# A change to a kernel

A Trainium2 kernel in Tile. Each change is traced through the code before it is run; then its result is given, and at the end why.

## The inputs

From the reference program:

~~~python
D_MODEL = 1024
BATCH = 1
SEQ = 128
DEPTH = 1
DEC_BATCH = 1
DEC_SEQ = 1024
PAST_LEN = 128
GRID_W = 64
NH_M = 4
DH_M = D_MODEL // NH_M
D_MLSTM = NH_M * DH_M
CHUNK = 64
N_Q = 8
N_KV = 2
G_Q = N_Q // N_KV
DH_A = 128
D_ATT_Q = N_Q * DH_A
D_ATT_KV = N_KV * DH_A
N_FREQ = DH_A // 4
ROPE_BASE = 10000.0
D_FF = 4 * D_MODEL
Q_BLOCK = 128
EPS = 1e-6
ALPHA = (2 * DEPTH) ** 0.25
BETA = (8 * DEPTH) ** -0.25
SPLITS = (D_MLSTM, D_MLSTM, D_MLSTM, D_MLSTM, 4 * NH_M, D_ATT_Q, D_ATT_KV, D_ATT_KV, D_MODEL, D_MODEL)
D_IN = sum(SPLITS)
kernel_name = 'hybrid_mlstm_gqa_dit_step'
_first_inputs = setup_inputs
_narrow_inputs = setup_inputs
~~~

The reference program's inputs, by name, type and shape:

~~~text
x_prompt: float32 [1, 128, 1024]
x_sample: float32 [1, 1024, 1024]
cache_k: float32 [1, 1, 128, 2, 128]
cache_v: float32 [1, 1, 128, 2, 128]
state_C: float32 [1, 1, 2, 4, 256, 256]
state_n: float32 [1, 1, 2, 4, 256]
state_m: float32 [1, 1, 2, 4]
c: float32 [1, 1024]
c_ctx: float32 [1024]
w_mod: float32 [1, 1024, 6144]
b_mod: float32 [1, 6144]
w_in: float32 [1, 1024, 7696]
b_gates: float32 [1, 16]
mlstm_norm_g: float32 [1, 1024]
q_norm_g: float32 [1, 128]
k_norm_g: float32 [1, 128]
w_bm: float32 [1, 1024, 1024]
w_ba: float32 [1, 1024, 1024]
w_out: float32 [1, 1024, 1024]
ln1_g: float32 [1, 1024]
ln1_b: float32 [1, 1024]
w_up: float32 [1, 1024, 4096]
w_down: float32 [1, 4096, 1024]
ln2_g: float32 [1, 1024]
ln2_b: float32 [1, 1024]
~~~

## The kernel

This version passes the check below. Parts that the changes do not touch are left out, as marked.

~~~python
from contextlib import ExitStack
import numpy as np
import concourse.bass as bass
import concourse.tile as tile
from concourse import mybir
from concourse._compat import with_exitstack
F32 = mybir.dt.float32
F32R = mybir.dt.float32r
AF = mybir.ActivationFunctionType
ALU = mybir.AluOpType
AX = mybir.AxisListType
D = 1024
KT = 8
NT = 9
NS = 8
TB = 384
NTB = 3
NH = 4
DH = 256
DFF = 4096
EPS = 1e-6
ALPHA = 2.0 ** 0.25
NEG = -1e30
RESERVE = 26.0
PRIME = 8
QM, KM, VM, OM, GT, QA, KA, VA, GM, GA = 0, 1024, 2048, 3072, 4096, 4112, 5136, 5392, 5648, 6672
@with_exitstack
def hybrid_step_kernel(
    ctx: ExitStack,
    tc: tile.TileContext,
    x_prompt, x_sample, cache_k, cache_v, state_C, state_n, state_m, c, c_ctx,
# ... lines 32 to 35 left out
):
    nc = tc.nc
    PSUM = bass.MemoryType.PSUM
    w_mod, w_in, w_bm, w_ba, w_out, w_up, w_down = (
        a[0] for a in (w_mod, w_in, w_bm, w_ba, w_out, w_up, w_down)
    )
    def pool(stack, name, bufs=1, **kw):
        return stack.enter_context(tc.tile_pool(name=name, bufs=bufs, reuse_waits="tile", **kw))
    def f(ap):
        return ap.bitcast(F32)
    cst = pool(ctx, "cst")
    tp = pool(ctx, "tp", 6)
    wp = pool(ctx, "wp", 4)
    rp = pool(ctx, "rp", 2)
    dr = pool(ctx, "dr", 1, space=bass.MemoryType.DRAM)
    def load(out, in_):
        nc.sync.dma_start(out=out, in_=in_)
    def store(out, in_):
        nc.sync.dma_start(out=out, in_=in_)
    def split(hi, lo, src):
        nc.scalar.activation(out=hi, in_=src, func=AF.Copy)
        nc.vector.tensor_tensor(out=lo, in0=src, in1=f(hi), op=ALU.subtract)
    def mm3(out, terms, start=True, stop=True):
        n = len(terms)
        for i, ((ah, al), (bh, bl)) in enumerate(terms):
            nc.tensor.matmul(out, lhsT=ah, rhs=bh, start=start and i == 0, stop=False)
            nc.tensor.matmul(out, lhsT=ah, rhs=bl, start=False, stop=False)
            nc.tensor.matmul(out, lhsT=al, rhs=bh, start=False, stop=stop and i == n - 1)
    def mm3g(out, terms, step, cost):
        n = len(terms)
        for i in range(0, n, step):
            mm3(out, terms[i:i + step], i == 0, i + step >= n)
            yield cost * step * 3
    def wslot(views, shape, wpool=None, tag="w"):
        raw = rp.tile([128, 1024], F32, tag="raw", name="raw")
        rv = raw[:].rearrange("p (k n) -> p k n", n=shape)
        for c0, ap in views:
            load(rv[:, :, c0:c0 + ap.shape[2]], ap)
        wpool = wpool or wp
        hi = wpool.tile([128, 1024], F32R, tag=tag + "h", name="wh")
        lo = wpool.tile([128, 1024], F32R, tag=tag + "l", name="wl")
        split(hi[:], lo[:], raw[:])
        return hi[:].rearrange("p (k n) -> p k n", n=shape), lo[:].rearrange("p (k n) -> p k n", n=shape)
    def kview(w):
        return w.rearrange("(k p) n -> p k n", p=128)
    def w_token(w, cols):
        v = kview(w)
        slots = []
        for q in range(4):
            views, c0 = [], 0
            for a, n in cols:
                views.append((c0, v[:, 2 * q:2 * q + 2, a:a + n]))
                c0 += n
            slots.append(wslot(views, 512))
        return [(slots[k // 2][0][:, k % 2, :], slots[k // 2][1][:, k % 2, :]) for k in range(KT)]
    def w_pair(w, a):
        v = kview(w)
        slots = [wslot([(0, v[:, 4 * q:4 * q + 4, a:a + 256])], 256) for q in range(2)]
        return [[(slots[k // 4][0][:, k % 4, 128 * m:128 * m + 128],
                  slots[k // 4][1][:, k % 4, 128 * m:128 * m + 128]) for k in range(KT)] for m in range(2)]
    def t_alloc():
        hi = tp.tile([128, KT, TB], F32R, tag="t", name="th")
        lo = tp.tile([128, KT, TB], F32R, tag="t", name="tl")
        return hi, lo
    def t_cols(t, k, s):
        o = (s % 3) * 128
        return t[0][:, k, o:o + 128], t[1][:, k, o:o + 128]
    ident = cst.tile([128, 128], F32, name="ident")
    sel = cst.tile([128, 2], F32, name="sel")
    mask = cst.tile([128, 2, 128], F32, name="mask")
    modT = cst.tile([128, 48, 2], F32, name="modT")
    sc1p = cst.tile([128, 8, 2], F32, name="sc1p")
    sc2p = cst.tile([128, 8, 2], F32, name="sc2p")
    bmT = cst.tile([128, 48], F32, name="bmT")
    silu = cst.tile([128, KT, 32], F32, name="silu")
    mg = cst.tile([128, 8], F32, name="mg")
    gq = cst.tile([128, 128], F32, name="gq")
    gk = cst.tile([128, 128], F32, name="gk")
    tmA = cst.tile([128, NT, 4, 4], F32, name="tmA")
    tmW = cst.tile([128, NT, 2, 4], F32, name="tmW")
    dec = cst.tile([128, 2, 4, NT], F32, name="dec")
    mhalf = cst.tile([128, 4], F32, name="mhalf")
    nc.gpsimd.memset(mhalf[:], -0.5)
    gmod = dr.tile([2, 2, 1024], F32, name="gmod")
    def mod_finish(n, ps, mmt, psx, tagx, brow, half=None):
# ... lines 121 to 124 left out
        if n // 2 in (2, 5):
            row = psx.tile([128, 512], F32, tag=tagx, name="modrow")
# ... lines 127 to 129 left out
        else:
            nb = w // 128
            b0 = a // 128
            mt = psx.tile([128, 4, 2], F32, tag=tagx, name="modt")
# ... lines 134 to 139 left out
    def xrow(s):
        return x_sample[0, 128 * s:128 * s + 128, :] if s < NS else x_prompt[0]
# ... lines 142 to 149 left out
    def gtile(shape=(128, 512)):
        return psg.tile(list(shape), F32, tag="g", name="g")
    def ttile(shape):
        return ps1.tile(list(shape), F32, tag="t", bufs=1, name="pt")
    def modulate(dst, s, srct, scp, sh0, tt):
        g = 0 if s < NS else 1
        for b in range(2):
            pt = tt([128, 4, 128])
            for j in range(4):
                k = 4 * b + j
                nc.tensor.transpose(pt[:, j, :], srct[:, k * 128:k * 128 + 128], ident[:])
            for j in range(4):
                k = 4 * b + j
                if b:
                    nc.scalar.activation(out=dst[:, k, :], in_=pt[:, j, :], func=AF.Identity,
                                         bias=modT[:, sh0 + k, g:g + 1], scale=scp[:, k, g:g + 1])
                else:
                    nc.vector.tensor_scalar(dst[:, k, :], pt[:, j, :], scp[:, k, g:g + 1],
                                            modT[:, sh0 + k, g:g + 1], ALU.mult, ALU.add)
    rot = [0]
    def ctile(shape):
        tag, bufs = (("kv", 2), ("t", 1), ("kv", 2))[rot[0] % 3]
        rot[0] += 1
        return ps1.tile(list(shape), F32, tag=tag, bufs=bufs, name="pc")
    kvd = [[dr.tile([128, 514], F32, name=f"kvd{h}_{s}") for s in range(NT)] for h in range(NH)]
    qd = [[dr.tile([128, 2, TB], F32, name=f"qd{h}_{b}") for b in range(NTB)] for h in range(NH)]
    hmd = [[dr.tile([128, 2, 128], F32, name=f"hmd{h}_{s}") for s in range(NT)] for h in range(NH)]
    ud = dr.tile([2, 2, 4, 1152], F32, name="ud")
    dd = dr.tile([2, 4, NT], F32, name="dd")
    qTd = [[dr.tile([128, 4, 128], F32, name=f"qTd{j}_{s}") for s in range(NT)] for j in range(2)]
    kTd = [dr.tile([128, 2, 128], F32, name=f"kTd{s}") for s in range(NT)]
    vd = [dr.tile([128, 256], F32, name=f"vd{s}") for s in range(NT)]
    gad = {nm: [[dr.tile([128, 2, TB], F32, name=f"{nm}{p}_{b}") for b in range(NTB)] for p in range(4)]
           for nm in ("om", "gm", "ga")}
    pad = [[dr.tile([128, 2, TB], F32, name=f"pa{p}_{b}") for b in range(NTB)] for p in range(4)]
    x1d = [dr.tile([128, D], F32, name=f"x1d{s}") for s in range(NT)]
    bsd = [[dr.tile([128, 2, 258], F32, name=f"bs{h}_{s}") for s in range(NS)] for h in range(NH)]
    C512, C384 = 0.2135, 0.16
    def proj_kv(h):
        w = w_token(w_in, [(KM + 256 * h, 256), (VM + 256 * h, 256)])
        yield 0
        for s in range(NT):
            g = gtile()
            yield from mm3g(g[:], [(t_cols(hT[s // 3], k, s), w[k]) for k in range(KT)], 2, C512)
            kv = stgs[-1].tile([128, 514], F32, tag="kv", name="kvs")
            nc.vector.tensor_copy(out=kv[:, 0:512], in_=g[:])
            nc.gpsimd.memset(kv[:, 512:513], 1.0)
            nc.gpsimd.memset(kv[:, 513:514], 0.0)
            store(kvd[h][s][:], kv[:])
    def proj_pair(a, dst):
        w = w_pair(w_in, a)
        yield 0
        for b in range(NTB):
            for m in range(2):
                g = gtile()
                yield from mm3g(g[:, 0:TB], [(w[m][k], (hT[b][0][:, k, :], hT[b][1][:, k, :])) for k in range(KT)], 2, C384)
                st = fmp.tile([128, TB], F32, tag="fm", name="fm")
                nc.vector.tensor_copy(out=st[:], in_=g[:, 0:TB])
                store(dst[b][:, m, :], st[:])
    def mod_late(n, half):
        a = 512 * n + 256 * half
        ps = gtile((128, 256))
        for q in range(2):
            raw = rp.tile([128, 1024], F32, tag="raw", name="raw")
# ... lines 214 to 219 left out
        if n // 2 in (2, 5):
            brow = stgs[-1].tile([128, 514], F32, tag="kv", name="brow")[0:2, 0:256]
            load(brow, b_mod[0, a:a + 256].partition_broadcast(2))
        mmt = stgs[-1].tile([128, 514], F32, tag="kv", name="mmt")[:, 0:256]
# ... lines 224 to 226 left out
        mod_finish(n, None, mmt, ps1, "t", brow, half)
    def run(gen):
        for _ in gen:
            pass
# ... lines 231 to 233 left out
    wgr = gwp.tile([128, KT, 16], F32, name="wgr")
    wgh = gwp.tile([128, KT, 4, 32], F32R, name="wgh")
    wgl = gwp.tile([128, KT, 4, 32], F32R, name="wgl")
    IG = gwp.tile([36, 1152], F32, name="IG")
    FF = gwp.tile([36, 1152], F32, name="FF")
    bg = gwp.tile([128, 1], F32, name="bg")
    m0 = gwp.tile([36, 1], F32, name="m0")
# ... lines 241 to 244 left out
    def gate_mm(g, b, ks, start, stop):
        mm3(g[:, 0:TB], [((wgh[:, k, :, :].rearrange("p g r -> p (g r)"), wgl[:, k, :, :].rearrange("p g r -> p (g r)")),
                          (hT[b][0][:, k, :], hT[b][1][:, k, :])) for k in ks], start, stop)
    with ExitStack() as s0:
        p0 = pool(s0, "p0", 1)
        cT = p0.tile([128, KT, 2], F32, name="cT")
        load(cT[:, :, 0:1], c.rearrange("b (p k) -> p k b", k=KT))
        load(cT[:, :, 1:2], c_ctx.rearrange("(p k o) -> p k o", k=KT, o=1))
        sg = p0.tile([128, KT, 2], F32, name="sg")
        nc.scalar.activation(out=sg[:], in_=cT[:], func=AF.Sigmoid)
        nc.vector.tensor_tensor(out=silu[:, :, 0:2], in0=cT[:], in1=sg[:], op=ALU.mult)
        bml = p0.tile([48, 128], F32, name="bml")
        def mod_load(n, q):
            ch = p0.tile([128, 4, 512], F32, tag="ch", bufs=4, name="ch")
            load(ch[:], wm[:, 4 * q:4 * q + 4, 512 * n:512 * n + 512])
            return ch
        def mod_mm(n, chs):
            ps = ps1.tile([128, 512], F32, tag="kv", bufs=2, name="pm")
            for q in range(2):
                for k in range(4):
                    nc.tensor.matmul(ps[32 * k:32 * k + 32, :], lhsT=silu[:, 4 * q + k, :], rhs=chs[q][:, k, :],
                                     start=q == 0, stop=q == 1)
            mmt = p0.tile([128, 4, 128], F32, tag="hf", bufs=2, name="mmt")[:].rearrange("p a b -> p (a b)")
            mod_finish(n, ps, mmt, ps1, "t", None)
# ... lines 269 to 274 left out
        for j, src in enumerate((0, 8, 4, 12)):
# ... lines 276 to 284 left out
        wz = p0.tile([128, D], F32, tag="xt", bufs=2, name="wz")[:].rearrange("p (k j r) -> p k j r", k=KT, j=4)
        nc.gpsimd.memset(wz, 0.0)
        for j, src in enumerate((0, 8, 4, 12)):
            nc.gpsimd.tensor_copy(out=wz[:, :, j, 0:4], in_=wgr[:, :, src:src + 4])
        split(wgh[:], wgl[:], wz)
        xT = p0.tile([128, 4, 1152], F32, name="xT")
        for s in range(NT):
            g = 0 if s < NS else 1
            o = (s % 3) * 128
            if s % 2:
                xt = p0.tile([128, D], F32, tag="xt", bufs=2, name="xt")
            else:
                xt = rp.tile([128, D], F32, tag="raw", name="xt")
# ... lines 298 to 302 left out
            hf = p0.tile([128, 4, 128], F32, tag="hf", bufs=2, name="hf")
# ... lines 304 to 317 left out
        go = ps1.tile([128, 2, 512], F32, tag="o", bufs=1, name="go")
        gs = ps1.tile([128, 512], F32, tag="s", bufs=1, name="gs")
# ... lines 320 to 326 left out
        for b in range(NTB):
            cuts = ((0, TB, 0),) if b < 2 else ((0, 256, 0), (256, TB, 1))
            for k in range(4, KT):
                hf = p0.tile([128, 4, 128], F32, tag="hf", bufs=2, name="hf")[:].rearrange("p a b -> p (a b)")
# ... lines 331 to 345 left out
    with ExitStack() as sg_:
        gp = pool(sg_, "gp", 1)
        T1 = gp.tile([36, 1152], F32, name="T1")
        BB = gp.tile([36, 1152], F32, name="BB")
        MM = gp.tile([36, 1152], F32, name="MM")
        MI = gp.tile([36, NT], F32, name="MI")
        K1 = gp.tile([128, 1152], F32, name="K1")
        K2 = gp.tile([64, 1152], F32, name="K2")
        UW = gp.tile([36, 2, 1152], F32, name="UW")
# ... lines 355 to 371 left out
        def cv(ap):
            return ap.rearrange("p (c t) -> p c t", t=128)
# ... lines 374 to 385 left out
        for d in range(2):
            store(o_m[0, 0, d].rearrange("(p o) -> p o", o=1), MM[32 * d:32 * d + 4, 1151:1152])
        def nat(dst, r, op):
            op(dst[r:r + 4, :], slice(0, 4), slice(0, 1152))
        def rows(src, dst, r0, op):
            op(dst[r0:r0 + 4], src[0:4, :])
            op(dst[r0 + 32:r0 + 36, 0:1024][:, ::-1], src[32:36, 0:1024])
            op(dst[r0 + 32:r0 + 36, 1024:1152][:, ::-1], src[32:36, 1024:1152])
        def ex(scale):
            return lambda o, i: nc.scalar.activation(out=o, in_=i, func=AF.Exp, scale=scale)
        nc.vector.tensor_tensor(out=cv(T1[:]), in0=cv(BB[:]), in1=MI[:].unsqueeze(2).to_broadcast([36, NT, 128]), op=ALU.add)
        rows(T1, UW[:, 1, :], 0, ex(1.0))
        decs = gp.tile([36, NT], F32, name="decs")
# ... lines 399 to 426 left out
    def mt(shape, tag, bufs=1, dt_=F32):
        return mp.tile(list(shape), dt_, tag=tag, bufs=bufs, name=tag)
    def load_kv(h, s):
        kv = mt([128, 514], "kvt", 2)
        load(kv[:], kvd[h][s][:])
        vh, vl = mt([128, 258], "vh", 2, F32R), mt([128, 258], "vl", 2, F32R)
        split(vh[:], vl[:], kv[:, 256:514])
        return kv, (vh, vl)
    def kv_update(kv, v, h, s, d):
        wk = mt([128, 256], "wk")
        nc.vector.tensor_scalar(wk[:], kv[:, 0:256], tmW[:, s, d, h:h + 1], None, ALU.mult)
        wh, wl = mt([128, 256], "wkh", 2, F32R), mt([128, 256], "wkl", 2, F32R)
        split(wh[:], wl[:], wk[:])
        out = []
        for m in range(2):
            ps = ps1.tile([128, 512], F32, tag="kv", bufs=2, name="kvp")
            sl = slice(128 * m, 128 * m + 128)
            mm3(ps[:, 0:258], [((wh[:, sl], wl[:, sl]), (v[0][:], v[1][:]))])
            out.append(ps)
        return out
    def load_state(dst, h, d):
        load(dst[:, :, 0:256], state_C[0, 0, d, h].rearrange("(k p) e -> p k e", p=128))
        load(dst[:, :, 256:257], state_n[0, 0, d, h].rearrange("(k p o) -> p k o", p=128, o=1))
        nc.gpsimd.memset(dst[:, :, 257:258], 0.0)
    def mlstm(h):
# ... lines 452 to 486 left out
        def finish_h(s, hs):
            pt = ttile([128, 2, 128])
            for m in range(2):
                nc.tensor.transpose(pt[:, m, :], hs[:, 128 * m:128 * m + 128], ident[:])
            ho = mt([128, 2, 128], "ho", 2)
            for m in range(2):
                nc.scalar.activation(out=ho[:, m, :], in_=pt[:, m, :], func=AF.Copy, scale=mg[:, 2 * h + m:2 * h + m + 1])
            store(hmd[h][s][:], ho[:])
# ... lines 495 to 497 left out
        for s in range(NT):
# ... lines 499 to 502 left out
            sp = ps1.tile([128, 512], F32, tag="s", bufs=1, name="sp")
# ... lines 504 to 528 left out
            op = ps1.tile([128, 2, 512], F32, tag="o", bufs=1, name="op")
# ... lines 530 to 569 left out
        yield 1
    def qk_prep(ps, nh, gain, s, dst, cache_out=None):
        n = nh * 128
        xq = mt([128, 4, 128], "xq", 4)
# ... lines 574 to 585 left out
        if s < NS:
# ... lines 587 to 597 left out
            nc.vector.tensor_tensor(out=xq, in0=xq, in1=tt, op=ALU.add)
        def fin():
            pt = ttile([128, 4, 128])
            for i in range(nh):
                nc.tensor.transpose(pt[:, i, :], xq[:, i, :], ident[:])
            qs = mt([128, 4, 128], "qs")
            nc.scalar.activation(out=qs[:, 0:nh, :], in_=pt[:, 0:nh, :], func=AF.Copy)
            store(dst, qs[:, 0:nh, :])
        return fin
    def tok_prep(cols, each):
        w = w_token(w_in, [(cols, 512)])
        yield 0
        fin = []
# ... lines 611 to 619 left out
    def proj_q(j):
        yield from tok_prep(QA + 512 * j, lambda g, s: qk_prep(g, 4, gq, s, qTd[j][s][:]))
    def kva(g, s):
        va = mt([128, 256], "va", 1)
        nc.scalar.activation(out=va[:], in_=g[:, 256:512], func=AF.Copy)
        store(vd[s][:], va[:])
        if s == NS:
            store(o_cv[0, 0].rearrange("t h d -> t (h d)"), va[:])
        return qk_prep(g, 2, gk, s, kTd[s][:], o_ck[0, 0] if s == NS else None)
    FT, FP = 9 * 24 * C512, 6 * 24 * C384
# ... lines 630 to 637 left out
        for nm, a in (("om", OM), ("gm", GM), ("ga", GA)):
# ... lines 639 to 666 left out
    def pull(t):
        while t > 0:
            x = next(fill, None)
            if x is None:
                return
            t -= x
            left[0] -= x
# ... lines 674 to 677 left out
        for _ in mlstm(h):
# ... lines 679 to 685 left out
    def at(shape, tag, bufs=1, dt_=F32):
        return ap_.tile(list(shape), dt_, tag=tag, bufs=bufs, name=tag)
    def t2(shape):
        return psg.tile(list(shape), F32, tag="g", name="t2")
    KH = at([128, 2, 1152], "kh", 1, F32R)
    KL = at([128, 2, 1152], "kl", 1, F32R)
    VH = at([128, NT, 256], "vh", 1, F32R)
    VL = at([128, NT, 256], "vl", 1, F32R)
    def prologue():
# ... lines 695 to 723 left out
        pkv.extend([wp.tile([128, 1024], F32R, tag="wh", name="pkh"), wp.tile([128, 1024], F32R, tag="wl", name="pkl")])
        split(pkv[0][:, 0:512], pkv[1][:, 0:512], pf[:, 0:512])
    pkv = []
    def gsplit(hi, lo, src):
        nc.gpsimd.tensor_copy(out=hi, in_=src)
        nc.gpsimd.tensor_tensor(out=lo, in0=src, in1=f(hi), op=ALU.subtract)
    def haT_out(hq, c0, pv):
        done_, n = 0, pv.shape[1]
        while done_ < n:
            b, o = divmod(c0 + done_, TB)
            w = min(n - done_, TB - o)
            split(haT[b][0][:, hq, o:o + w], haT[b][1][:, hq, o:o + w], pv[:, done_:done_ + w])
            done_ += w
    def load_q(hq, s0, n):
        q = at([128, 2, 128], "qf", 2)
        for i in range(n):
            load(q[:, i, :], qTd[hq // 4][s0 + i][:, hq % 4, :])
        return q
    qblk, pblk, pexp = {}, {}, {}
    units = [(b, hq, i) for b in range(4) for hq in range(8) for i in range(2)]
    def att_s(u):
# ... lines 745 to 751 left out
        sa = ps2.tile([128, 2, 512], F32, tag="sa", bufs=2, name="sa")
        sb = ps2.tile([128, 512], F32, tag="sb", bufs=1, name="sb")
# ... lines 754 to 757 left out
        nm = at([128, 2], "nm", 3)
        rs = at([128, 2], "rs", 3)
# ... lines 760 to 770 left out
    def att_t(u, g):
        b, hq, i = units[u]
        if i == 0:
            pblk[u // 2, g] = (at([128, 3, 256], "ph", 6, F32R), at([128, 3, 256], "pl", 6, F32R))
        hi, lo = pblk[u // 2, g]
        pt = t2([128, 3, 128])
        for k in range(3):
            kt = 3 * g + k
            nc.tensor.transpose(pt[:, k, :], pexp[u][:, kt * 128:kt * 128 + 128], ident[:])
        split(hi[:, :, i * 128:i * 128 + 128], lo[:, :, i * 128:i * 128 + 128], pt[:])
    def att_v(n):
        b, hq, _ = units[2 * n]
        j = hq // 4
        pv = ps2.tile([128, 512], F32, tag="v", bufs=1, name="pv")
        for kt in range(NT):
            hi, lo = pblk[n, kt // 3]
            sl = slice(128 * j, 128 * j + 128)
            mm3(pv[:, 0:256], [((VH[:, kt, sl], VL[:, kt, sl]), (hi[:, kt % 3, :], lo[:, kt % 3, :]))], kt == 0, kt == NT - 1)
            yield
        haT_out(hq, 256 * b, pv[:, 0:256])
        yield
    def att_prompt(j):
        raw = rp.tile([128, 1024], F32, tag="raw", name="pq")
        qf, pe = raw[:, 0:512], raw[:, 512:1024]
        load(qf, qTd[j][NS][:].rearrange("p h t -> p (h t)"))
        qh = wp.tile([128, 1024], F32R, tag="wh", name="pqh")[:, 0:512]
        ql = wp.tile([128, 1024], F32R, tag="wl", name="pql")[:, 0:512]
# ... lines 798 to 803 left out
        nm = at([128, 4], "pnm", 2)
        rs = at([128, 4], "prs", 2)
# ... lines 806 to 816 left out
        hi, lo = pkv[0][:, 512:1024], pkv[1][:, 512:1024]
# ... lines 818 to 824 left out
    def prompt_all():
        for j in range(2):
            yield from att_prompt(j)
    def step(gen, n):
        for _ in range(n):
            if gen is not None:
                next(gen, None)
# ... lines 832 to 838 left out
    haT.extend(t_alloc() for _ in range(NTB))
    pr = prompt_all()
    NU = len(units)
    gv = None
    for u in range(NU):
        last = u % 2
# ... lines 845 to 867 left out
    def dt_(shape, tag, bufs=1, ty=F32):
        return dp.tile(list(shape), ty, tag=tag, bufs=bufs, name=tag)
    def g3t(shape=(128, 512)):
        return ps3.tile(list(shape), F32, tag="g", name="g3")
    def t3(shape):
        return ps3t.tile(list(shape), F32, tag="t", name="t3")
    def resident(w, feature, qs=range(8)):
        v = kview(w)
        out = []
        for q in qs:
            wpl = wp if q < 4 else xw
            if feature:
                p, half = q // 2, q % 2
                out.append(wslot([(0, v[:, 4 * half:4 * half + 4, 256 * p:256 * p + 256])], 256, wpl))
            else:
                half, kq = q // 4, q % 4
                out.append(wslot([(0, v[:, 2 * kq:2 * kq + 2, 512 * half:512 * half + 512])], 512, wpl))
        return out
    def feat(ws, m, k):
        hi, lo = ws[2 * (m // 2) + k // 4]
        c0 = 128 * (m % 2)
        return hi[:, k % 4, c0:c0 + 128], lo[:, k % 4, c0:c0 + 128]
    def make_hmo(b, t, hs=range(NH)):
        for h in hs:
            om = dt_([128, 2, TB], "m", 8)
            hm = dt_([128, 2, TB], "m", 8)
            load(om[:], gad["om"][h][b][:])
            for i in range(3):
                load(hm[:, :, 128 * i:128 * i + 128], hmd[h][3 * b + i][:])
            nc.scalar.activation(out=om[:], in_=om[:], func=AF.Sigmoid)
            nc.vector.tensor_tensor(out=om[:], in0=om[:], in1=hm[:], op=ALU.mult)
            split(t[0][:, 2 * h:2 * h + 2, :], t[1][:, 2 * h:2 * h + 2, :], om[:])
    def x_alloc():
        return (t2x.tile([128, KT, TB], F32R, tag="x", name="xh"), t2x.tile([128, KT, TB], F32R, tag="x", name="xl"))
# ... lines 902 to 918 left out
    for b in range(NTB):
        mg_ = mrg[b]
        for p in range(4):
# ... lines 922 to 932 left out
            if b + 1 < NTB:
                make_hmo(b + 1, hmo[b + 1], (p,))
    def ln_stats(st, mk):
        mv = mk([128, 2], "bmv", 2)
        nc.vector.bn_aggr(out=mv[:], in_=st[:].rearrange("p a b -> p (a b)"))
        rs = mk([128, 1], "brs", 2)
        nc.gpsimd.tensor_scalar(rs[:], mv[:, 1:2], EPS, None, ALU.add)
        nc.gpsimd.tensor_tensor(out=rs[:], in0=rs[:], in1=mhalf[:, 0:1], op=ALU.pow)
        return mv, rs
    def layer_norm(y, mk, gain, bias):
        st = mk([128, 2, 6], "bst", 2)
        for i in range(2):
            nc.vector.bn_stats(out=st[:, i, :], in_=y[:, 512 * i:512 * i + 512])
        mv, rs = ln_stats(st, mk)
        nc.vector.tensor_scalar(y, y, mv[:, 0:1], rs[:], ALU.subtract, ALU.mult)
        nc.gpsimd.tensor_tensor(out=y, in0=y, in1=gain, op=ALU.mult)
        nc.vector.tensor_tensor(out=y, in0=y, in1=bias, op=ALU.add)
    x1s = []
    def modulate2(s):
        if s % 3 == 0:
            h2T.append(t_alloc())
        hf = dt_([128, KT, 128], "m", 8)
        modulate(hf, s, x1s[s], sc2p, 24, t3)
        o = (s % 3) * 128
        split(h2T[s // 3][0][:, :, o:o + 128], h2T[s // 3][1][:, :, o:o + 128], hf[:])
    wo = resident(w_out, False)
    l1g = dt_([128, D], "m", 8)
    l1b = dt_([128, D], "m", 8)
    g1t = dt_([128, D], "m", 8)
    load(l1g[:], ln1_g[0].partition_broadcast(128))
    load(l1b[:], ln1_b[0].partition_broadcast(128))
    h2T = []
    for s in range(NT):
        if s in (0, NS):
            load(g1t[:], gmod[0, 0 if s < NS else 1, :].partition_broadcast(128))
        xt = dt_([128, D], "m", 8)
        load(xt[:], xrow(s))
        for half in range(2):
            g = g3t()
            terms = []
            for k in range(KT):
                hi, lo = wo[4 * half + k // 2]
                terms.append((t_cols(mrg[s // 3], k, s), (hi[:, k % 2, :], lo[:, k % 2, :])))
            mm3(g[:], terms)
            cs = slice(512 * half, 512 * half + 512)
            yt = dt_([128, 512], "m", 8)
            nc.vector.tensor_tensor(out=yt[:], in0=g[:], in1=g1t[:, cs], op=ALU.mult)
            nc.vector.scalar_tensor_tensor(out=xt[:, cs], in0=xt[:, cs], scalar=ALPHA, in1=yt[:], op0=ALU.mult, op1=ALU.add)
        layer_norm(xt[:], dt_, l1g[:], l1b[:])
        store(x1d[s][:], xt[:])
        x1s.append(xt)
        if s:
            modulate2(s - 1)
    st3.close()
    st4 = ctx.enter_context(ExitStack())
    ps4 = pool(st4, "ps4", 3, space=PSUM)
    fp = pool(st4, "fp", 1)
    def ft(shape, tag, bufs=1, ty=F32):
        return fp.tile(list(shape), ty, tag=tag, bufs=bufs, name=tag)
    NFB = DFF // 256
    wdv = kview(w_down)
    def up(fb, mid=None, each=None):
        w = w_pair(w_up, 256 * fb)
        ah = ft([128, 2, 1152], "ah", 2, F32R)
        al = ft([128, 2, 1152], "al", 2, F32R)
        for b in range(NTB):
            for m in range(2):
                if (b, m) == (1, 1) and mid:
                    mid()
                g = ps4.tile([128, 512], F32, tag="u", name="u4")
                mm3(g[:, 0:TB], [(w[m][k], (h2T[b][0][:, k, :], h2T[b][1][:, k, :])) for k in range(KT)])
                r = ft([128, 512], "r", 2)[:, 0:TB]
                nc.scalar.activation(out=r, in_=g[:, 0:TB], func=AF.Relu)
                nc.vector.tensor_tensor(out=r, in0=r, in1=r, op=ALU.mult)
                sl = slice(b * TB, b * TB + TB)
                split(ah[:, m, sl], al[:, m, sl], r)
                if each:
                    each()
        return ah, al
    def down(fbs, parts, last):
        ws = [(a, m, wslot([(0, wdv[:, 2 * fb + m:2 * fb + m + 1, :])], 1024)) for fb, a in zip(fbs, parts) for m in range(2)]
        for s in range(NT):
            ts_ = slice(128 * s, 128 * s + 128)
            if last:
                st = ft([128, 2, 6], "bst", 2)
            for half in range(2):
                cs = slice(512 * half, 512 * half + 512)
                g = ps4.tile([128, 512], F32, tag="d", name="d4")
                mm3(g[:], [((a[0][:, m, ts_], a[1][:, m, ts_]), (w[0][:, 0, cs], w[1][:, 0, cs])) for a, m, w in ws])
                if fbs[0] == 0:
                    nc.vector.tensor_copy(out=acc[:, s, cs], in_=g[:])
                elif not last:
                    nc.vector.tensor_tensor(out=acc[:, s, cs], in0=acc[:, s, cs], in1=g[:], op=ALU.add)
                else:
                    tm = ft([128, 512], "r", 2)
                    nc.vector.tensor_tensor(out=tm[:], in0=g[:], in1=g2t[0 if s < NS else 1][:, cs], op=ALU.mult)
                    nc.vector.tensor_tensor(out=acc[:, s, cs], in0=acc[:, s, cs], in1=tm[:], op=ALU.add)
                    nc.vector.bn_stats(out=st[:, half, :], in_=acc[:, s, cs])
            if last:
                if s:
                    finish(s - 1, *fin)
                fin = ln_stats(st, ft)
        if last:
            finish(NT - 1, *fin)
    g2t = []
    def residual(s):
        if not g2t:
            for g in range(2):
                t = ft([128, D], f"g2{g}")
                load(t[:], gmod[1, g, :].partition_broadcast(128))
                g2t.append(t)
        x1 = ft([128, D], "x1")
        load(x1[:], x1d[s][:])
        y = acc[:, s, :]
        nc.vector.tensor_tensor(out=y, in0=y, in1=g2t[0 if s < NS else 1][:], op=ALU.mult)
        nc.vector.scalar_tensor_tensor(out=y, in0=x1[:], scalar=ALPHA, in1=y, op0=ALU.mult, op1=ALU.add)
    def finish(s, mv, rs):
        out = y_sample[0, 128 * s:128 * s + 128, :] if s < NS else y_prompt[0]
        nmu = ft([128, 1], "nmu", 2)
        nc.vector.tensor_scalar(nmu[:], mv[:, 0:1], -1.0, None, ALU.mult)
        n = 1 if s < NS else 2
        for i in range(n):
            w = D // n
            cs = slice(w * i, w * i + w)
            y = acc[:, s, cs]
            nc.scalar.activation(out=y, in_=y, func=AF.Identity, bias=nmu[:])
            nc.vector.scalar_tensor_tensor(out=y, in0=y, scalar=rs[:], in1=l2g[:, cs], op0=ALU.mult, op1=ALU.mult)
            (nc.gpsimd if s < NS else nc.vector).tensor_tensor(out=y, in0=y, in1=l2b[:, cs], op=ALU.add)
            store(out[:, cs], y)
    a = up(0, lambda: modulate2(NS))
    st3r.close()
    st4r = ctx.enter_context(ExitStack())
    accp = pool(st4r, "accp", 1, side="right")
    acc = accp.tile([128, NT, D], F32, name="acc")
    for fb in range(NFB - 2):
        nxt = up(fb + 1)
        down([fb], [a], False)
        a = nxt
    todo = list(range(NT))
    def some():
        for _ in range(2):
            if todo:
                residual(todo.pop(0))
    b = up(NFB - 1, None, some)
    while todo:
        some()
    l2 = tp.tile([128, 2, D], F32, tag="t", name="l2")
    l2g, l2b = l2[:, 0, :], l2[:, 1, :]
    load(l2g, ln2_g[0].partition_broadcast(128))
    load(l2b, ln2_b[0].partition_broadcast(128))
    down([NFB - 2, NFB - 1], [a, b], True)
_INS = ['x_prompt', 'x_sample', 'cache_k', 'cache_v', 'state_C', 'state_n', 'state_m', 'c', 'c_ctx',
        'w_mod', 'b_mod', 'w_in', 'b_gates', 'mlstm_norm_g', 'q_norm_g', 'k_norm_g', 'w_bm', 'w_ba', 'w_out',
        'ln1_g', 'ln1_b', 'w_up', 'w_down', 'ln2_g', 'ln2_b']
_OUTS = [((1, 128, 1024), 'float32'), ((1, 1024, 1024), 'float32'), ((1, 1, 128, 2, 128), 'float32'),
         ((1, 1, 128, 2, 128), 'float32'), ((1, 1, 2, 4, 256, 256), 'float32'), ((1, 1, 2, 4, 256), 'float32'),
# ... lines 1089 to 1107 left out
def kernel(**inputs):
# ... lines 1109 to 1114 left out
    for name, a in [(k, inputs[k]) for k in _INS] + _constants():
        a = np.ascontiguousarray(a)
        arrays[f"in_{name}_dram"] = a
        args.append(nc.dram_tensor(f"in_{name}_dram", a.shape, _mybir.dt.from_np(a.dtype), kind="ExternalInput").ap())
    for i, (shape, dtype) in enumerate(_OUTS):
        dt = _mybir.dt.from_np(np.dtype(dtype))
        args.append(nc.dram_tensor(f"out_{i}_dram", shape, dt, kind="ExternalOutput").ap())
# ... lines 1122 to 1126 left out
~~~

## The check

Each version is built for the chip and then run in the instruction-level simulator with its race detector on. The run must end, and the outputs must be finite and agree with the reference within bounds. A version can fail by a data race, a semaphore race, a deadlock, NaN or inf, wrong values, a read of memory that it has not written, or a refusal by the build. The simulator fills memory that was never written with NaN and refuses most reads of bytes that still belong to an earlier tile. Tile gives a tile its slot at its first write; tiles of one tag take their slots in the order in which the code first writes them, while other ready work may be reordered; a deadlock over slots is found when the kernel is built. The race detector takes semaphore waits and drains, with what follows from them, as order. Queue order serves between TensorE's matmuls and transposes, except in the row-tile case below; on another engine it does not order a compute instruction's write after an earlier compute instruction's read, whatever the distance. It also counts as data races, when nothing orders them, two engines on one PSUM bank and 32-partition quadrant, reads included; two matmuls from different row tiles of one tiling mode into one bank and quadrant; and two Pool instructions in which different Q7 cores both read or both write the same 16 partitions, the cores being counted from each operand's start partition. A wait on an engine's compute instruction covers its earlier compute instructions. Most reads of SBUF or PSUM bytes last written under another tensor's name are refused, padding included.

## Change 1, to the kernel above

~~~diff
--- before.py
+++ after.py
@@ -15,6 +15,8 @@
 NS = 8
 TB = 384
 NTB = 3
+NFB = 16
+SORD = (0, 1, 2, 6, 7, 8, 3, 4, 5)
 NH = 4
 DH = 256
 DFF = 4096
@@ -947,10 +949,10 @@
         nc.vector.tensor_scalar(y, y, mv[:, 0:1], rs[:], ALU.subtract, ALU.mult)
         nc.gpsimd.tensor_tensor(out=y, in0=y, in1=gain, op=ALU.mult)
         nc.vector.tensor_tensor(out=y, in0=y, in1=bias, op=ALU.add)
-    x1s = []
+    x1s = {}
     def modulate2(s):
-        if s % 3 == 0:
-            h2T.append(t_alloc())
+        if s // 3 not in h2T:
+            h2T[s // 3] = t_alloc()
         hf = dt_([128, KT, 128], "m", 8)
         modulate(hf, s, x1s[s], sc2p, 24, t3)
         o = (s % 3) * 128
@@ -961,9 +963,9 @@
     g1t = dt_([128, D], "m", 8)
     load(l1g[:], ln1_g[0].partition_broadcast(128))
     load(l1b[:], ln1_b[0].partition_broadcast(128))
-    h2T = []
-    for s in range(NT):
-        if s in (0, NS):
+    h2T = {}
+    for i, s in enumerate(SORD):
+        if s in (0, NS) or SORD[i - 1] == NS:
             load(g1t[:], gmod[0, 0 if s < NS else 1, :].partition_broadcast(128))
         xt = dt_([128, D], "m", 8)
         load(xt[:], xrow(s))
@@ -980,107 +982,266 @@
             nc.vector.scalar_tensor_tensor(out=xt[:, cs], in0=xt[:, cs], scalar=ALPHA, in1=yt[:], op0=ALU.mult, op1=ALU.add)
         layer_norm(xt[:], dt_, l1g[:], l1b[:])
         store(x1d[s][:], xt[:])
-        x1s.append(xt)
-        if s:
-            modulate2(s - 1)
+        x1s[s] = xt
+        if i:
+            modulate2(SORD[i - 1])
     st3.close()
     st4 = ctx.enter_context(ExitStack())
     ps4 = pool(st4, "ps4", 3, space=PSUM)
-    fp = pool(st4, "fp", 1)
-    def ft(shape, tag, bufs=1, ty=F32):
-        return fp.tile(list(shape), ty, tag=tag, bufs=bufs, name=tag)
-    NFB = DFF // 256
+    tf = pool(st4, "tf", 1)
     wdv = kview(w_down)
-    def up(fb, mid=None, each=None):
-        w = w_pair(w_up, 256 * fb)
-        ah = ft([128, 2, 1152], "ah", 2, F32R)
-        al = ft([128, 2, 1152], "al", 2, F32R)
-        for b in range(NTB):
-            for m in range(2):
-                if (b, m) == (1, 1) and mid:
-                    mid()
-                g = ps4.tile([128, 512], F32, tag="u", name="u4")
-                mm3(g[:, 0:TB], [(w[m][k], (h2T[b][0][:, k, :], h2T[b][1][:, k, :])) for k in range(KT)])
-                r = ft([128, 512], "r", 2)[:, 0:TB]
-                nc.scalar.activation(out=r, in_=g[:, 0:TB], func=AF.Relu)
-                nc.vector.tensor_tensor(out=r, in0=r, in1=r, op=ALU.mult)
-                sl = slice(b * TB, b * TB + TB)
-                split(ah[:, m, sl], al[:, m, sl], r)
-                if each:
-                    each()
-        return ah, al
-    def down(fbs, parts, last):
+    acts = {}
+    for nm in ("s2", "s3", "a22"):
+        acts[nm] = tuple(tf.tile([128, 4, TB], F32R, tag=nm + e, name="tf" + nm + e) for e in "hl")
+    def act_forms(mk):
+        acts["a11"] = tuple(t[:, 0:4, :] for t in h2T[1])
+        acts["a12"] = tuple(t[:, 4:8, :] for t in h2T[1])
+        acts["s1"] = tuple(t[:, 0:4, :] for t in h2T[2])
+        acts["s4"] = tuple(t[:, 4:8, :] for t in h2T[2])
+        for k in range(4):
+            full = []
+            for nm in ("a11", "s1", "a12", "s4"):
+                t = mk([128, TB], "v" + nm)
+                nc.gpsimd.tensor_tensor(out=t[:], in0=f(acts[nm][0][:, k, :]), in1=f(acts[nm][1][:, k, :]), op=ALU.add)
+                full.append(t)
+                yield
+            b11, b12, b21, b22 = full
+            t3 = mk([128, TB], "vs3")
+            for dst, x, y, nm in ((t3, b22, b12, "s3"), (b11, b12, b11, "s1"), (b22, b22, b11, "s2"), (b21, b21, b22, "a22")):
+                nc.gpsimd.tensor_tensor(out=dst[:], in0=x[:], in1=y[:], op=ALU.subtract)
+                split(acts[nm][0][:, k, :], acts[nm][1][:, k, :], dst[:])
+                yield
+    def residual(mk, acc_s, s, g2):
+        nc.gpsimd.tensor_tensor(out=acc_s, in0=acc_s, in1=g2, op=ALU.mult)
+        for half in range(2):
+            cs = slice(512 * half, 512 * half + 512)
+            x1 = mk([128, 512], "x", 2)
+            load(x1[:], x1d[s][:, cs])
+            nc.vector.scalar_tensor_tensor(out=acc_s[:, cs], in0=x1[:], scalar=ALPHA, in1=acc_s[:, cs], op0=ALU.mult, op1=ALU.add)
+    def finish(mk, acc_s, s, l2, mv, rs, n):
+        out = y_sample[0, 128 * s:128 * s + 128, :] if s < NS else y_prompt[0]
+        nmu = mk([128, 1], "nmu", 2)
+        nc.vector.tensor_scalar(nmu[:], mv[:, 0:1], -1.0, None, ALU.mult)
+        w = D // n
+        for i in range(n):
+            cs = slice(w * i, w * i + w)
+            y = acc_s[:, cs]
+            nc.scalar.activation(out=y, in_=y, func=AF.Identity, bias=nmu[:])
+            nc.vector.scalar_tensor_tensor(out=y, in0=y, scalar=rs[:], in1=l2[0][:, cs], op0=ALU.mult, op1=ALU.mult)
+            (nc.gpsimd if n == 1 else nc.vector).tensor_tensor(out=y, in0=y, in1=l2[1][:, cs], op=ALU.add)
+            store(out[:, cs], y)
+    def down(mk, acc, toks, fbs, parts, g2, l2, split_last):
+        last = g2 is not None
         ws = [(a, m, wslot([(0, wdv[:, 2 * fb + m:2 * fb + m + 1, :])], 1024)) for fb, a in zip(fbs, parts) for m in range(2)]
-        for s in range(NT):
-            ts_ = slice(128 * s, 128 * s + 128)
+        fin = None
+        for i, s in enumerate(toks):
+            ts_ = slice(128 * i, 128 * i + 128)
             if last:
-                st = ft([128, 2, 6], "bst", 2)
+                st = mk([128, 2, 6], "bst", 2)
             for half in range(2):
                 cs = slice(512 * half, 512 * half + 512)
                 g = ps4.tile([128, 512], F32, tag="d", name="d4")
                 mm3(g[:], [((a[0][:, m, ts_], a[1][:, m, ts_]), (w[0][:, 0, cs], w[1][:, 0, cs])) for a, m, w in ws])
                 if fbs[0] == 0:
-                    nc.vector.tensor_copy(out=acc[:, s, cs], in_=g[:])
+                    nc.vector.tensor_copy(out=acc[:, i, cs], in_=g[:])
                 elif not last:
-                    nc.vector.tensor_tensor(out=acc[:, s, cs], in0=acc[:, s, cs], in1=g[:], op=ALU.add)
+                    nc.vector.tensor_tensor(out=acc[:, i, cs], in0=acc[:, i, cs], in1=g[:], op=ALU.add)
                 else:
-                    tm = ft([128, 512], "r", 2)
-                    nc.vector.tensor_tensor(out=tm[:], in0=g[:], in1=g2t[0 if s < NS else 1][:, cs], op=ALU.mult)
-                    nc.vector.tensor_tensor(out=acc[:, s, cs], in0=acc[:, s, cs], in1=tm[:], op=ALU.add)
-                    nc.vector.bn_stats(out=st[:, half, :], in_=acc[:, s, cs])
+                    tm = mk([128, 512], "x", 2)
+                    nc.vector.tensor_tensor(out=tm[:], in0=g[:], in1=g2[0 if s < NS else 1][:, cs], op=ALU.mult)
+                    nc.vector.tensor_tensor(out=acc[:, i, cs], in0=acc[:, i, cs], in1=tm[:], op=ALU.add)
+                    nc.vector.bn_stats(out=st[:, half, :], in_=acc[:, i, cs])
             if last:
-                if s:
-                    finish(s - 1, *fin)
-                fin = ln_stats(st, ft)
+                if fin:
+                    finish(mk, *fin, 1)
+                fin = (acc[:, i, :], s, l2, *ln_stats(st, mk))
         if last:
-            finish(NT - 1, *fin)
-    g2t = []
-    def residual(s):
-        if not g2t:
-            for g in range(2):
-                t = ft([128, D], f"g2{g}")
-                load(t[:], gmod[1, g, :].partition_broadcast(128))
-                g2t.append(t)
-        x1 = ft([128, D], "x1")
-        load(x1[:], x1d[s][:])
-        y = acc[:, s, :]
-        nc.vector.tensor_tensor(out=y, in0=y, in1=g2t[0 if s < NS else 1][:], op=ALU.mult)
-        nc.vector.scalar_tensor_tensor(out=y, in0=x1[:], scalar=ALPHA, in1=y, op0=ALU.mult, op1=ALU.add)
-    def finish(s, mv, rs):
-        out = y_sample[0, 128 * s:128 * s + 128, :] if s < NS else y_prompt[0]
-        nmu = ft([128, 1], "nmu", 2)
-        nc.vector.tensor_scalar(nmu[:], mv[:, 0:1], -1.0, None, ALU.mult)
-        n = 1 if s < NS else 2
-        for i in range(n):
-            w = D // n
-            cs = slice(w * i, w * i + w)
-            y = acc[:, s, cs]
-            nc.scalar.activation(out=y, in_=y, func=AF.Identity, bias=nmu[:])
-            nc.vector.scalar_tensor_tensor(out=y, in0=y, scalar=rs[:], in1=l2g[:, cs], op0=ALU.mult, op1=ALU.mult)
-            (nc.gpsimd if s < NS else nc.vector).tensor_tensor(out=y, in0=y, in1=l2b[:, cs], op=ALU.add)
-            store(out[:, cs], y)
-    a = up(0, lambda: modulate2(NS))
+            finish(mk, *fin, 2 if split_last else 1)
+    def load_l2(l2):
+        load(l2[0], ln2_g[0].partition_broadcast(128))
+        load(l2[1], ln2_b[0].partition_broadcast(128))
+    s4a = ctx.enter_context(ExitStack())
+    fa = pool(s4a, "fa", 1)
+    def fat(shape, tag, bufs=1, ty=F32):
+        return fa.tile(list(shape), ty, tag=tag, bufs=bufs, name=tag)
+    def up_plain(fb, each):
+        w = w_pair(w_up, 256 * fb)
+        ah = fat([128, 2, TB], "ah", 2, F32R)
+        al = fat([128, 2, TB], "al", 2, F32R)
+        for m in range(2):
+            g = ps4.tile([128, 512], F32, tag="u", name="u4")
+            mm3(g[:, 0:TB], [(w[m][k], (h2T[0][0][:, k, :], h2T[0][1][:, k, :])) for k in range(KT)])
+            r = fat([128, TB], "r", 2)[:]
+            nc.scalar.activation(out=r, in_=g[:, 0:TB], func=AF.Relu)
+            nc.vector.tensor_tensor(out=r, in0=r, in1=r, op=ALU.mult)
+            split(ah[:, m, :], al[:, m, :], r)
+            each()
+        return ah, al
+    late_ = [SORD[-1]]
+    def last_mod():
+        if late_:
+            modulate2(late_.pop())
+    a = up_plain(0, lambda: None)
+    nxt = up_plain(1, last_mod)
     st3r.close()
-    st4r = ctx.enter_context(ExitStack())
-    accp = pool(st4r, "accp", 1, side="right")
-    acc = accp.tile([128, NT, D], F32, name="acc")
-    for fb in range(NFB - 2):
-        nxt = up(fb + 1)
-        down([fb], [a], False)
-        a = nxt
-    todo = list(range(NT))
+    s4r = ctx.enter_context(ExitStack())
+    psx = pool(s4r, "psx", 1, space=PSUM, side="right")
+    s4b = ctx.enter_context(ExitStack())
+    ar0 = pool(s4b, "ar0", 1, side="right")
+    acc0 = ar0.tile([128, 3, D], F32, name="acc0")
+    s4t = ctx.enter_context(ExitStack())
+    tt4 = pool(s4t, "tt4", 1, side="right")
+    forms = act_forms(lambda shape, tag: tt4.tile(list(shape), F32, tag=tag, name=tag))
+    def some_forms():
+        next(forms, None)
+        next(forms, None)
+    T0 = (0, 1, 2)
+    for fb in range(NFB - 3):
+        down(fat, acc0, T0, [fb], [a], None, None, False)
+        a, nxt = nxt, up_plain(fb + 2, some_forms)
+    for _ in forms:
+        pass
+    s4t.close()
+    s4f = ctx.enter_context(ExitStack())
+    ff = pool(s4f, "ff", 1, side="right")
+    def fft(shape, tag, bufs=1, ty=F32):
+        return ff.tile(list(shape), ty, tag=tag, bufs=bufs, name=tag)
+    g2a = fft([128, D], "g20")
+    load(g2a[:], gmod[1, 0, :].partition_broadcast(128))
+    l2a = fft([128, 2, D], "l2a")
+    load_l2((l2a[:, 0, :], l2a[:, 1, :]))
+    todo = list(T0)
     def some():
         for _ in range(2):
             if todo:
-                residual(todo.pop(0))
-    b = up(NFB - 1, None, some)
+                s = todo.pop(0)
+                residual(fft, acc0[:, s, :], s, g2a[:])
+    down(fat, acc0, T0, [NFB - 3], [a], None, None, False)
+    a, nxt = nxt, up_plain(NFB - 1, some)
+    wuv = kview(w_up)
+    ORDER = ("a11", "s2", "s1", "s3", "s4", "a12", "a22")
+    BANK = "xyzyzxy"
+    uf = tp.tile([128, 6, 512], F32R, tag="t", name="uf")
+    ab = tp.tile([128, 4, 768], F32R, tag="t", name="ab")
+    cnt = [0]
+    def up_forms(fb):
+        raw = []
+        for kh in range(2):
+            t = rp.tile([128, 1024], F32, tag="raw", name="raw")[:].rearrange("p (k n) -> p k n", n=256)
+            load(t, wuv[:, 4 * kh:4 * kh + 4, 256 * fb:256 * fb + 256])
+            raw.append(t)
+        a11, a21 = raw[0][:, :, 0:128], raw[0][:, :, 128:256]
+        a12, a22 = raw[1][:, :, 0:128], raw[1][:, :, 128:256]
+        tmp = [wp.tile([128, 1024], F32R, tag="w" + e, name="wt" + e) for e in "hl"]
+        tmp = [f(t[:, 512 * i:512 * i + 512]).rearrange("p (k n) -> p k n", n=128) for t in tmp for i in range(2)]
+        def comb(i, x, y, op):
+            nc.gpsimd.tensor_tensor(out=tmp[i], in0=x, in1=y, op=op)
+            return tmp[i]
+        def form(src):
+            j = cnt[0] % 3
+            cnt[0] += 1
+            hi, lo = (uf[:, j + 3 * e, :].rearrange("p (k n) -> p k n", n=128) for e in range(2))
+            split(hi, lo, src)
+            return hi, lo
+        s1 = comb(0, a21, a22, ALU.add)
+        s2 = comb(1, s1, a11, ALU.subtract)
+        yield form(a11)
+        yield form(s2)
+        yield form(s1)
+        s3 = comb(2, a11, a21, ALU.subtract)
+        yield form(s3)
+        s4 = comb(3, a12, s2, ALU.subtract)
+        yield form(s4)
+        yield form(a12)
+        yield form(a22)
+    def up_begin(fb):
+        gen = up_forms(fb)
+        return gen, [next(gen) for _ in range(3)]
+    pre = up_begin(0)
+    down(fft, acc0, T0, [NFB - 2, NFB - 1], [a, nxt], [g2a], (l2a[:, 0, :], l2a[:, 1, :]), False)
+    s4f.close()
+    s4b.close()
+    s4a.close()
+    ar = pool(s4r, "ar", 1, side="right")
+    acc = ar.tile([128, 6, D], F32, name="acc")
+    fp = pool(st4, "fp", 1)
+    def ft(shape, tag, bufs=1, ty=F32):
+        return fp.tile(list(shape), ty, tag=tag, bufs=bufs, name=tag)
+    def half_out(a, m, b, src):
+        r = ft([128, TB], "r", 2)[:]
+        nc.scalar.activation(out=r, in_=src, func=AF.Relu)
+        nc.scalar.activation(out=r, in_=r, func=AF.Square)
+        sl = slice(b * TB, b * TB + TB)
+        split(a[0][:, m, sl], a[1][:, m, sl], r)
+    def up_halves(pre, a, each):
+        gen, w = pre
+        bank, u = {}, {}
+        def tmp(nm):
+            u[nm] = ft([128, 512], "x", 2)[:, 0:TB] if nm == "v" else ft([128, TB], nm)[:]
+            return u[nm]
+        def tsum(out, x, y):
+            nc.vector.tensor_tensor(out=out, in0=x, in1=y, op=ALU.add)
+        for j, nm in enumerate(ORDER):
+            fresh = BANK[j] not in bank
+            if fresh:
+                bank[BANK[j]] = (ps4.tile([128, 512], F32, tag="u", name="u4") if BANK[j] == "z" else
+                                 psx.tile([128, 512], F32, tag=BANK[j], name="ps" + BANK[j]))
+            o = bank[BANK[j]][:, 0:TB]
+            (wh, wl), (bh, bl) = w[j], acts[nm]
+            for k in range(4):
+                for i, (x, y) in enumerate(((wh, bh), (wh, bl), (wl, bh))):
+                    nc.tensor.matmul(o, lhsT=x[:, k, :], rhs=y[:, k, :], start=fresh and k == 0 and i == 0,
+                                     stop=k == 3 and i == 2, skip_group_check=True)
+            if j == 0:
+                nc.scalar.activation(out=tmp("u1"), in_=o, func=AF.Copy)
+            elif j == 1:
+                tsum(tmp("u2"), u["u1"], o)
+            elif j == 2:
+                nc.scalar.activation(out=tmp("v"), in_=o, func=AF.Copy)
+            elif j == 3:
+                u3 = ft([128, TB], "r", 2)[:]
+                tsum(u3, u["u1"], o)
+                nc.gpsimd.tensor_tensor(out=u["v"], in0=u3, in1=u["v"], op=ALU.add)
+                half_out(a, 1, 1, u["v"])
+            elif j == 4:
+                tsum(u["u2"], u["u2"], o)
+                half_out(a, 0, 1, u["u2"])
+            elif j == 5:
+                half_out(a, 0, 0, o)
+            else:
+                tsum(u["u1"], u["u1"], o)
+                half_out(a, 1, 0, u["u1"])
+            x = next(gen, None)
+            if x is not None:
+                w.append(x)
+            each()
+        return a
+    aa = (ft([128, 2, 768], "aah", 1, F32R), ft([128, 2, 768], "aal", 1, F32R))
+    aa = ((aa[0][:], aa[1][:]), (ab[:, 0:2, :], ab[:, 2:4, :]))
+    T1 = (3, 4, 5, 6, 7, 8)
+    a = up_halves(pre, aa[0], lambda: None)
+    pre = up_begin(1)
+    todo, g2b = [], []
+    def some1():
+        if todo:
+            i, s = todo.pop(0)
+            if s in (3, NS):
+                g2b.append(ft([128, D], f"g2{len(g2b)}"))
+                load(g2b[-1][:], gmod[1, len(g2b) - 1, :].partition_broadcast(128))
+            residual(ft, acc[:, i, :], s, g2b[-1][:])
+    for fb in range(NFB - 2):
+        nxt = up_halves(pre, aa[(fb + 1) % 2], lambda: None)
+        pre = up_begin(fb + 2)
+        down(ft, acc, T1, [fb], [a], None, None, False)
+        a = nxt
+    todo = list(enumerate(T1))
+    nxt = up_halves(pre, aa[1], some1)
     while todo:
-        some()
+        some1()
     l2 = tp.tile([128, 2, D], F32, tag="t", name="l2")
-    l2g, l2b = l2[:, 0, :], l2[:, 1, :]
-    load(l2g, ln2_g[0].partition_broadcast(128))
-    load(l2b, ln2_b[0].partition_broadcast(128))
-    down([NFB - 2, NFB - 1], [a, b], True)
+    l2 = (l2[:, 0, :], l2[:, 1, :])
+    load_l2(l2)
+    down(ft, acc, T1, [NFB - 2, NFB - 1], [a, nxt], [g[:] for g in g2b], l2, True)
 _INS = ['x_prompt', 'x_sample', 'cache_k', 'cache_v', 'state_C', 'state_n', 'state_m', 'c', 'c_ctx',
         'w_mod', 'b_mod', 'w_in', 'b_gates', 'mlstm_norm_g', 'q_norm_g', 'k_norm_g', 'w_bm', 'w_ba', 'w_out',
         'ln1_g', 'ln1_b', 'w_up', 'w_down', 'ln2_g', 'ln2_b']
~~~

### Trace

1. The hunks, in order.
 - Constants: `NFB = 16` and `SORD`, the token-block order 0,1,2,6,7,8,3,4,5.
 - Output projection: `x1s` and `h2T` become dicts; `g1t` reload condition changes; `modulate2` follows `SORD`. Tags "m" (8) and "t" (6).
 - New left pools `tf` (six [128,4,384] tiles) and `fa`; `act_forms` rewrites half of `h2T[2]`; `residual`, `finish` and `down` take an allocator.
 - Phase 0, blocks 0–2: `up_plain`, `acc0`, right pools `psx`, `ar0`, `tt4`, `ff`.
 - Phase 1, blocks 3–8: `uf` and `ab` on tag "t"; `up_forms` on tags "raw" (2), "wh" and "wl" (4 each); `up_halves` on banks x, y, z; pools `ar` and `fp`.

2. `g1t`. i=0, s=0 loads row 0. i=5, s=8 loads row 1. i=6, s=3 has `SORD[5] == NS`, so row 0 is loaded again. At i=0, `SORD[-1]` is 5, harmless. `modulate2` runs for 0,1,2,6,7,8,3,4 in the loop and for 5 in `last_mod`, before `st3r.close()`. `h2T` pairs are created in the order 0, 2, 1; all three exist before `act_forms` first resumes in `up_plain(2)`. Which pool holds `mrg` is in left-out lines.

3. Is the seven-product algebra right? With B11, B21 in `h2T[1]` and B12, B22 in `h2T[2]`, the forms are s3 = B22−B12, s1 = B12−B11 (T1), s2 = B22−T1 (T2), a22 = B21−T2. The weight forms are S1 = A21+A22, S2 = S1−A11, S3 = A11−A21, S4 = A12−S2.
 Bank x holds P1, then P1+P2. Bank y holds P6, then P6+P7, then P6+P7+A22·(B21−T2). Bank z holds P5, then P5+P3. Reads: u1=P1, u2=P1+P6; j=3 gives P1+P6+P7+P5, which is C22, sent to `half_out(a, 1, 1)`; j=4 gives C12 to (0,1); j=5 gives C11 to (0,0); j=6 gives C21 to (1,0). All match.

4. Written-bits: `start` is true only on the first matmul of a fresh bank, and later products have it false, so they add where the bits are set. The Trainium skill's PSUM page says first_mm clears bits over the bank and quadrants written and that a synchronised read in mid-accumulation is allowed. Each bank has one tile, so no other group clears it. Banks: ps4 has tags u and d at 3 each, 6 banks; psx has 2; total 8.

5. `act_forms` trips: 8 yields per k, 32 in all. `some_forms` takes 2, called twice in each of 13 passes, 52 resumes, and the drain loop follows. T3 is formed before b22 is overwritten by T2. The `s4` and `a12` tiles keep the original B22 and B21.

6. SBUF in phase 1, bytes per partition. cst: 512+32+1024+384+64+64+192+1024+32+512+512+576+288+288+32 = 5536. tp 6×12288 = 73728; wp 8×4096 = 32768; rp 8192. Sum 120224. tf 6×6144 = 36864. fp: r 3072, x 4096, u1 and u2 3072, aah and aal 12288, g20 and g21 8192, small statistics 320: 31040. ar 24576. Total 212704, against about 208 KiB (about 212,800). It fits by about 100 bytes on the printed tiles; left-out lines could add something, so this remains tight but not refuted.

7. Tag "t" in phase 1: `uf` first written at `up_begin(0)`, after the last read of `h2T[0]` in `up_plain(NFB - 1)`. 6×512×4 = 12288 bytes fits the slot. `ab` takes the second slot of that pair. Fine.

8. What does `up_begin(0)` leave live? `[next(gen) for _ in range(3)]` runs to `yield form(s1)`. Done so far: both raw loads; `comb(0)` and `comb(1)`, which write the "wh" scratch; forms a11, s2, s1. Not yet issued: `s3 = comb(2, a11, a21, ALU.subtract)`, `form(s3)`, `s4 = comb(3, a12, s2, ALU.subtract)`, `form(s4)`, `form(a12)`, `form(a22)`. So raw[0] is still to be read by `comb(2)`, raw[1] by `comb(3)` and the last two forms, and the "wh" scratch by `comb(3)`. The "wl" scratch has not been written; its first write is `comb(2)`.

9. The next line is `down(fft, acc0, T0, [NFB - 2, NFB - 1], ...)`. Its `ws` list makes four `wslot` calls, each beginning with `raw = rp.tile([128, 1024], F32, tag="raw", name="raw")` and a load. `rp = pool(ctx, "rp", 2)`: both slots belong to the forms' raws. Can the first of these loads ever get a slot?
 - It needs raw[0] or raw[1] released.
 - raw[0] is released only after `comb(2)`, code that comes from the first `next(gen, None)` in `up_halves`, after `down`.
 - The scheduler may pull independent work forward, so the late position alone is not fatal. `comb(2)` runs on Pool and reads data already there.
 - `comb(2)` is however the first write of the "wl" scratch. In code order the four `wl` tiles of `down` are first written before it, each by `split(hi[:], lo[:], raw[:])`.
 - Tiles of one tag are first written in code order, so `comb(2)` waits until all four splits have been placed.
 - Those splits read the raws whose loads are waiting for a "raw" slot.

 The circle is closed: raw slot → `comb(2)` → "wl" order → `down`'s splits → `down`'s raw load → raw slot.

10. Does raw[1] offer a way out? Its readers include `comb(3)`, which writes the second half of the same "wl" scratch, and `form(a22)`, which lies later still and rewrites `uf` column cnt 6 % 3 = 0, after the matmuls on form s3. s3 comes from `comb(2)`. So raw[1] waits behind the same instruction.

11. A second circle with the "wh" tag: 4 buffers, one held by the scratch until `comb(3)`. `down` needs four "wh" tiles live together, since each `mm3` of a token block reads all of `ws`. The fourth waits for the scratch, `comb(3)` waits for the "wl" scratch, and that stands behind the fourth `wl`, which reads the fourth `hi`. This would close even with more raw slots.

12. Phase 1's loop repeats the shape: `pre = up_begin(fb + 2)` and then `down([fb])` with two `wslot` calls against both raw slots held. The fault is thus met first at phase 0's last `down` and again in every trip.

13. Could reuse be allowed by dropping raws earlier? The release depends on all accessors, and `comb(2)` reads `a11, a21`, views of raw[0], so no. The lazy generator, not the loads, fixes the order.

14. Ranking: the slot circle of steps 9–11 needs no particular schedule and is found while slots are given out, in the build. The space margin of step 6 is only a possibility, and the algebra and banks close. The forecast is a deadlock over the "raw" and "wl"/"wh" slots at the last `down` of phase 0.

Verdict before the run: it deadlocks (chance of passing: 8 in 100).

### Result

The version deadlocked.

~~~text
DeadlockException: Deadlock detected!
Tile raw_19937 (needed by I-19938, InstDMACopy from kernel.py::54) is waiting for a slot of tag 'raw' (without tag= or offset=, a tile's tag is its name) of pool 'rp' (bufs=2); all of that tag's slots are held by raw_19923, raw_19925.
If the tiles on a line above must be live at the same time, raise bufs= for their tag or give some of them another tag.
  line 1283, in kernel: with _tile.TileContext(nc) as tc:
~~~

## Trying a fix

Steps 8, 9 and 12 found it. The message's holders `raw_19923` and `raw_19925` match the two raws of `up_begin(0)`, and `raw_19937` the first load of the following `down`. Both calls of `down` must precede `up_begin`; finishing the forms early is impossible with three `uf` pairs.

~~~diff
--- before.py
+++ after.py
@@ -1158,6 +1158,6 @@
         gen = up_forms(fb)
         return gen, [next(gen) for _ in range(3)]
+    down(fft, acc0, T0, [NFB - 2, NFB - 1], [a, nxt], [g2a], (l2a[:, 0, :], l2a[:, 1, :]), False)
     pre = up_begin(0)
-    down(fft, acc0, T0, [NFB - 2, NFB - 1], [a, nxt], [g2a], (l2a[:, 0, :], l2a[:, 1, :]), False)
     s4f.close()
     s4b.close()
@@ -1232,6 +1232,6 @@
     for fb in range(NFB - 2):
         nxt = up_halves(pre, aa[(fb + 1) % 2], lambda: None)
+        down(ft, acc, T1, [fb], [a], None, None, False)
         pre = up_begin(fb + 2)
-        down(ft, acc, T1, [fb], [a], None, None, False)
         a = nxt
     todo = list(enumerate(T1))
~~~

Between `up_begin` and the fourth later form, no printed line now asks for a "raw", "wh" or "wl" tile, so each slot wait points to earlier code. `down` still reads the same `a`, and `aa` is rewritten only after its reader. No space is added, but the margin of step 6 rests on left-out lines, and a fault in the seven products could have been hidden. Passing is likelier than not. Chance of passing: 77 in 100.

The patched version passed the check.

The run confirms that the reordered calls build and that the values hold; the patched version was not run on a chip. The patch cures the fault and gives up the forms' head start over `down` in code order. "Both calls of `down` must precede `up_begin`" is too strong: building `ws` alone before it would also clear "raw", though the last block 0–2 call's four weights fill "wh" and "wl". Neither hunk was tested alone.

## Why change 1 failed

Two rules of Tile decide: tiles of one tag are first written in code order, and a slot is freed only after every access to its tile. Where the slots of a tag do not suffice for the tiles held and those asked for next, the last access to one of the held tiles must therefore be able to run without the tiles that wait for its slot. Before the change each `wslot` call issued load and split together, so a raw had all its readers in code before the next was asked for.

On a chip. The build stops while the instructions are being ordered, so no program exists and nothing reaches a chip.

The trace in hindsight. Steps 8 and 9 decided it, and both hold. Recounted: 8 × 4 = 32 yields against 52 resumes; 3 + 3 + 2 = 8 banks; 212704 bytes, about 100 under about 212,800.

The message names the waiting tile and both holders of the raw circle; the link through the first-write order of "wl" is read from the code. Step 11's second circle over "wh" is not reported by the message, though the code supports it, and no run tested it with more raw slots. Step 12's repeat in the loop was not reported by the failing run; the patched version reorders that place as well.

The patched version keeps the tiles, the products and the banks of the change, so its pass bears out the space of step 6, the values of step 3 and the bank sharing of step 4 within the check. The exact margin of step 6 still depends on left-out lines adding nothing.

To carry over. When a generator is primed part-way before code that allocates from the same tags, list which tiles its unissued steps still read and which tile each step first writes, then check slot counts and first-write order against the code that comes in between.
